# A change to a kernel

A Trainium2 kernel in raw Bass. Each change is traced through the code before it is run; then its result is given, and at the end why.

## The inputs

From the reference program:

~~~python
D_MODEL = 2048
BATCH = 1
SEQ = 256
DEPTH = 1
DEC_BATCH = 8
DEC_SEQ = 1
PAST_LEN = 2048
PAGE_SIZE = 128
F32 = jnp.float32
HEAD_DIM = 128
RET_HEADS = D_MODEL // (2 * HEAD_DIM)
NSA_HEADS = D_MODEL // (2 * HEAD_DIM)
NSA_KV_HEADS = 2
RET_W = RET_HEADS * HEAD_DIM
NSA_W = NSA_HEADS * HEAD_DIM
KV_W = NSA_KV_HEADS * HEAD_DIM
MIX_W = RET_W + NSA_W
RET_CHUNK = 128
RET_ROPE_THETA = 10000.0
ROPE_THETA = 500000.0
ROT_DIM = HEAD_DIM // 4
CMP_BLOCK = 64
SEL_TOPK = 16
WINDOW = 512
WIN_Q_BLOCK = 128
SEL_Q_BLOCK = 64
N_GROUPS = 4
EXPERTS_PER_GROUP = 8
N_EXPERTS = N_GROUPS * EXPERTS_PER_GROUP
EXPERT_TOPK = 2
D_EXPERT = 512
MOE_BLOCK = 128
LN_EPS = 1e-5
GN_EPS = 1e-5
NEG = -1e30
DEEPNORM_ALPHA = (2 * DEPTH) ** 0.25
DEEPNORM_BETA = (8 * DEPTH) ** -0.25
SPLITS = (RET_W, RET_W, RET_W, RET_W, NSA_W, KV_W, KV_W, KV_W, KV_W, KV_W, KV_W, NSA_HEADS * 3)
IN_W = sum(SPLITS)
kernel_name = 'retnet_nsa_hymba_hmoe_deepnorm_step'
~~~

The reference program's inputs, by name, type and shape:

~~~text
x_prompt: float32 [1, 256, 2048]
x_sample: float32 [8, 1, 2048]
cache_cmp_k: float32 [1, 160, 128, 2, 128]
cache_cmp_v: float32 [1, 160, 128, 2, 128]
cache_sel_k: float32 [1, 160, 128, 2, 128]
cache_sel_v: float32 [1, 160, 128, 2, 128]
cache_win_k: float32 [1, 8, 512, 2, 128]
cache_win_v: float32 [1, 8, 512, 2, 128]
state_ret: float32 [1, 8, 8, 128, 128]
page_table: int32 [8, 16]
w_in: float32 [1, 2048, 6680]
w_cmp_k: float32 [1, 64, 128]
w_cmp_v: float32 [1, 64, 128]
ret_gn_g: float32 [1, 1024]
w_o: float32 [1, 2048, 2048]
ln1_g: float32 [1, 2048]
ln1_b: float32 [1, 2048]
w_group: float32 [1, 2048, 4]
b_group: float32 [1, 4]
w_expert: float32 [1, 2048, 32]
b_expert: float32 [1, 32]
w_gate: float32 [1, 32, 2048, 512]
w_up: float32 [1, 32, 2048, 512]
w_down: float32 [1, 32, 512, 2048]
ln2_g: float32 [1, 2048]
ln2_b: float32 [1, 2048]
~~~

## The kernel

This version passes the check below. Parts that the changes do not touch are left out, as marked.

~~~python
from contextlib import ExitStack
import numpy as np
import concourse.bass as bass
from concourse import mybir
F32 = mybir.dt.float32
I32 = mybir.dt.int32
ALU = mybir.AluOpType
F32R = mybir.dt.float32r
ACT = mybir.ActivationFunctionType
AX_X = mybir.AxisListType.X
P = 128
D = 2048
KT = D // P
NP_TOK, NS_TOK = 256, 8
T = NP_TOK + NS_TOK
TOK = ((0, 128), (128, 128), (256, 8))
DH = 128
H = 8
KV = 2
# ... lines 20 to 24 left out
CHUNK = 512
# ... lines 26 to 30 left out
NG, EPG, NE, DE = 4, 8, 32, 512
BS = 64
NOVER = 2 * T // BS
NB = NE + NOVER
FAR = 65536.0
SCALE = DH ** -0.5
ALPHA = 2.0 ** 0.25
# ... lines 38 to 44 left out
def _layout(parts):
    at, places = 0, {}
# ... lines 47 to 53 left out
def constants():
# ... lines 55 to 61 left out
    (cr, sr), (cn, sn) = _rope_table(places, DH, 10000.0), _rope_table(places, DH // 4, 500000.0)
    twice = lambda t: np.concatenate([t.T, t.T], 0)
    crossed = np.concatenate([sr.T, -sr.T], 0)
    half = np.arange(16)
# ... lines 66 to 80 left out
    last = slot == BS - 1
# ... lines 82 to 98 left out
    row = np.arange(64)
# ... lines 100 to 114 left out
class Counter:
    def __init__(self, eng, sem):
        self.eng, self.sem, self.base, self.k, self.i, self.per = eng, sem, 0, 0, None, 0
    def enter(self, i, per):
        self.base, self.k, self.i, self.per = self.base + self.k, 0, i, per
    def leave(self, turns):
        assert self.k == self.per, (self.k, self.per)
        self.base, self.k, self.i = self.base + self.per * turns, 0, None
    def value(self):
        return self.base + self.k if self.i is None else self.i * self.per + (self.base + self.k)
    def link(self, ins):
        ins.then_inc(self.sem, 1)
        self.k += 1
        self.eng.wait_ge(self.sem, self.value())
class Memory:
    pass
def view(base, first, *dims):
    v = base[:, first:first + int(np.prod(dims))]
    if len(dims) == 1:
        return v
    names = "abcd"[:len(dims)]
    return v.rearrange(f"p ({' '.join(names)}) -> p {' '.join(names)}", **dict(zip(names, dims)))
class Taker:
    def __init__(self, base, first, end):
        self.base, self.at, self.end = base, first, end
    def __call__(self, *dims):
        v = view(self.base, self.at, *dims)
        self.at += int(np.prod(dims))
        assert self.at <= self.end, (self.at, self.end)
        return v
RING, PROJ = 0, 20480
WORK = PROJ + 2 * IN_W
KVC = WORK + 7168
CONST = KVC + 1024
MISC = CONST + 3200
XT0 = 47816
END = XT0 + KT * T
KEEP = 850
SLOT = 4 * CHUNK
# ... lines 154 to 160 stand in the diff
    c + 2 * DH * r for r in range(4) for c in (RQ, RK, RV, RG))
N_TILES = 2 * len(GROUP_COLS)
Q_TILE, R_TILE = 12, 20
FRONT_SLOTS = 6
G_Q, G_RQ, G_RK, G_KV5, G_KVW, G_RV, G_RG = range(7)
N_WIN = 6
def phase_f(nc, a, o, m, sem):
    arena, ps, ft, cst = m.arena, m.ps, m.xt, m.cst
    _, CP = constants()[0]
    c_ = lambda n, r=P: cst[0:r, CP[n][0]:CP[n][0] + CP[n][1]]
    ident = c_("ident")
    take = Taker(arena, 0, KVC)
    ring = take(FRONT_SLOTS, KT, DH)
    x = take(KT, T)
    gath, wsl = take(16, KV * DH), take(16, DH)
    wrep = take(2, DH)
    w_gl, gl_sb = take(KT, 32), take(T)
    tok = take(6, 2, KV * DH)
    cw = take(2, 2, KV * DH)
    kt, ck_t, v_t = take(2, KV, T), take(KV, T), take(2, NP_TOK)
# ... lines 181 to 184 left out
    mx, nm, sm, rc = (take(2, 2, 3) for _ in range(4))
# ... lines 186 to 193 left out
    stats, agg, rstd = take(2, 2, 6), take(2, 2, 2), take(2, 2)
    gn_t = take(H)
    page_of, half_of, gather_row, eighth = (take(n).bitcast(I32) for n in (2, 8, 8, NS_TOK))
    s_t, rows = m.s_t, m.rows
# ... lines 198 to 203 left out
    S = {n: sem(n) for n in names.split()}
# ... lines 205 to 214 left out
    with nc.Block() as block:
        @block.sync
        def _(sp):
            for part in (0, 1):
                sp.dma_start(x[:, 8 * part:8 * part + 8, :],
                             a["x_t"].rearrange("p (k t) -> p k t", k=KT)[:, 8 * part:8 * part + 8, :]).then_inc(loaded[part], 16)
            for n in range(N_TILES):
                if n >= FRONT_SLOTS:
                    sp.wait_ge(S["tile_done"], n - FRONT_SLOTS + 1)
                col = GROUP_COLS[n // 2] + DH * (n % 2)
                sp.dma_start(ring[:, n % FRONT_SLOTS], w_in[:, :, col:col + DH]).then_inc(w_full[n % FRONT_SLOTS], 16)
            sp.wait_ge(S["gath_free"], 17)
            sp.wait_ge(S["wsl_free"], 9)
# ... lines 228 to 230 left out
        def _(pool):
            pool.memset(zero, 0.0).then_inc(S["zero_ready"], 1)
            pool.memset(w_gl, 0.0).then_inc(S["zero_ready"], 1)
            for g in (0, 1):
                src = a["page_table"][4 * g:4 * g + 4, :].rearrange("s n -> (s n)").unsqueeze(1).unsqueeze(2)
                pool.dma_start(page_of[:, g:g + 1], src.broadcast_to([64, 2, 1])).then_inc(S["rows_in"], 16)
# ... lines 237 to 243 left out
            for kind in (0, 1):
                for quarter in range(4):
                    pool.wait_ge(S["wsl_free"], 4 * kind + quarter + 1)
                    pool.dma_start(wsl, a[("w_cmp_k", "w_cmp_v")[kind]][quarter * 16:quarter * 16 + 16, :]
                                   .unsqueeze(0).broadcast_to([P, 16, DH])).then_inc(S["wsl_in"], 16)
# ... lines 249 to 264 left out
        def _(act):
# ... lines 266 to 268 left out
            act.dma_start(w_gl[:, :, 0:NGL], a["w_gl"].rearrange("p (k n) -> p k n", k=KT)).then_inc(S["gl_in"], 16)
# ... lines 270 to 277 left out
            def tok_out(p):
                act.wait_ge(S["k_tok"], p + 1)
                A.copy(tok[:, p], ps[:, 2 + p % 2, :].rearrange("p (t c) -> p t c", t=2)).then_inc(S["tok_in"], 1)
# ... lines 281 to 284 left out
            def take_tile(n):
                act.wait_ge(S["tile_done"], n + 1)
                bank = ps[:, n % 2, 0:T]
                if n < 4:
                    A.copy(kt[:, n // 2, n % 2], bank).then_inc(S["a_free"], 1)
                elif n < 6:
                    A.copy(ck_t[:, n % 2], bank).then_inc(S["a_free"], 1)
                elif n < Q_TILE:
# ... lines 293 to 295 left out
                    A.copy(v_t[:, n % 2], bank[:, 0:NP_TOK]).then_inc(S["a_free"], 1)
                elif n < R_TILE:
# ... lines 298 to 300 left out
                    A.copy(q_t[:, i % 3], bank).then_inc(S["a_free"], 1)
                else:
                    r, j = (n - R_TILE) // 8, (n - R_TILE) % 8
                    h = 2 * r + j % 2
                    if j in (4, 5):
# ... lines 306 to 308 left out
                        A.copy(rv_t[:, j % 2], bank[:, 0:NP_TOK]).then_inc(S["a_free"], 1)
                    elif j in (6, 7):
# ... lines 311 to 313 left out
                        A.activation(rg_t[:, j % 2], bank[:, 0:NP_TOK], ACT.Silu).then_inc(S["a_free"], 1)
# ... lines 315 to 323 left out
            def retained(h):
# ... lines 325 to 327 left out
                A.activation(k_dec[:, u], ps[:, 2 + u, 256:512].rearrange("p (t d) -> p t d", t=2), ACT.Copy,
                             scale=c_("k_dec")[:, h:h + 1]).then_inc(S["r_kv"], 1)
            for n in range(N_TILES + 3):
# ... lines 331 to 336 left out
                if n == 10:
                    act.wait_ge(S["c4_ready"], 1)
                    A.copy(kc4, ps[:, 4, 0:8].rearrange("p (k b) -> p k b", k=KV))
                    A.copy(vc4[0:4, :], ps[0:4, 4, 256:512]).then_inc(S["c4_in"], 1)
                if n == 12:
                    act.wait_ge(S["gl_done"], 1)
                    A.copy(gl_sb, ps[:, 4, 0:T]).then_inc(S["gl_ev"], 1)
                if n == 13:
                    act.wait_ge(S["gl_fold"], 1)
                    A.activation(gates, ps[:, 5, 0:64].rearrange("p (t c) -> p t c", t=2)[:, :, 0:NGL], ACT.Sigmoid)
                    A.activation(gate_s[0:NS_TOK], ps[0:NS_TOK, 5, 64:64 + NGL], ACT.Sigmoid).then_inc(S["gates_in"], 1)
                    act.wait_ge(S["gates_in"], 1)
                    act.dma_start(m.ps_g, gate_s[0:NS_TOK]).then_inc(S["gate_out"], 16)
# ... lines 350 to 353 left out
                if Q_TILE + 3 <= n < R_TILE + 3:
                    act.wait_ge(S["n_pt"], n - Q_TILE - 2)
                    A.copy(prob_t[:, 0:512], ps[:, 4, :]).then_inc(S["a_pt"], 1)
# ... lines 357 to 362 left out
                if Q_TILE + 3 <= n < R_TILE + 3:
                    i = n - Q_TILE - 3
                    act.wait_ge(S["n_o"], i + 1)
                    A.copy(ft[:, H + i, 0:NP_TOK], ps[:, 7, 0:NP_TOK]).then_inc(S["n_out"], 1)
                if n >= R_TILE + 6:
                    r, j = (n - R_TILE) // 8, (n - R_TILE) % 8
                    if j in (6, 7):
                        h = 2 * r + j - 6
                        act.wait_ge(S["r_var"], h + 1)
                        A.activation(rstd[:, h % 2], agg[:, h % 2, :, 1], ACT.Sqrt, bias=c_("eps")).then_inc(S["r_std"], 1)
            act.wait_ge(S["s_rows"], 1)
            A.copy(rows[0:64, 0:3, :], ps[0:64, 2, 0:384].rearrange("p (g d) -> p g d", g=3))
            A.copy(rows[0:32, 3, :], ps[0:32, 2, 384:512]).then_inc(S["s_rows_in"], 1)
            act.wait_ge(S["s_rows_in"], 1)
            act.dma_start(m.ps_v.rearrange("s (h d) -> (s h) d", d=DH), rows[0:64, 0, :]).then_inc(S["s_kept"], 16)
            act.dma_start(m.kv5_d.rearrange("s x d -> (s x) d"), rows[0:64, 2, :]).then_inc(S["s_kept"], 16)
            act.dma_start(m.kvw_d.rearrange("s x d -> (s x) d"), rows[0:32, 3, :]).then_inc(S["s_kept"], 16)
# ... lines 380 to 388 left out
        def _(v):
# ... lines 390 to 398 left out
            def rope_full(n):
# ... lines 400 to 404 left out
                bank = ps[:, n % 2, 0:T]
# ... lines 406 to 408 left out
                v.sem_inc(S["v_free"], 1)
                v.tensor_tensor(by_head(G_RK if is_k else G_RQ)[:, h], r_tmp[0][:, NP_TOK:T], r_tmp[1][:, NP_TOK:T], ALU.add)
                done.link(v.tensor_tensor(out[:, 0:NP_TOK], r_tmp[0][:, 0:NP_TOK], r_tmp[1][:, 0:NP_TOK], ALU.add))
                v.sem_inc(S["r_k" if is_k else "r_q"], 1)
# ... lines 413 to 425 left out
            def shares(i):
# ... lines 427 to 438 left out
                v.sem_inc(S["n_prob"], 1)
            def masked(h):
                v.wait_ge(S["r_tr"], h + 1)
                v.tensor_tensor(att[:, h % 2], ps[:, 4 + h % 2, 0:256].rearrange("p (c i) -> p c i", c=2),
                                c_("dmask")[:, h * P:(h + 1) * P].unsqueeze(1).broadcast_to([P, 2, P]), ALU.mult).then_inc(S["r_attd"], 1)
# ... lines 444 to 448 left out
            def normed(h):
                u = h % 2
                v.wait_ge(S["r_o"], h + 1)
                bank = ps[:, 4 + u]
# ... lines 453 to 457 left out
                v.bn_aggr(agg[:, u, 1], stats[:, u, 1]).then_inc(S["r_var"], 1)
# ... lines 459 to 461 left out
                v.tensor_scalar(o_n[:, u, 1], o1[:, u], agg[:, u, 1, 0:1], rstd[:, u, 1:2], ALU.subtract, ALU.mult).then_inc(S["r_on"], 1)
# ... lines 463 to 540 left out
        def _(pe):
            def half(n, part):
# ... lines 543 to 559 left out
            def to_rows(n, src):
# ... lines 561 to 563 left out
                for t in (0, 1):
                    at = t * 256 + kv * P
# ... lines 566 to 738 left out
def phase_s(nc, a, o, m, sem):
    arena, ps, xt, ident, tr = m.arena, m.ps, m.xt, m.cst[:, 0:P], m.s_t
    (_, CP), (_, CS), _ = constants()
# ... lines 742 to 757 left out
    stats, agg, std = w(6), w(2), w(1)
# ... lines 759 to 773 left out
    S = {n: sem(n) for n in names.split()}
# ... lines 775 to 777 left out
    with nc.Block() as block:
        @block.sync
        def _(sp):
# ... lines 781 to 807 left out
        def _(pool):
# ... lines 809 to 820 left out
        def _(act):
# ... lines 822 to 831 left out
            def exps(h):
                act.wait_ge(S["s_nm"], h + 1)
                A.activation(prob[:, h, :], prob[:, h, :], ACT.Exp, bias=nm[:, h, 0:1], accum_out=sums[:, h, 0:1])
                A.activation(probw[:, h, :], probw[:, h, :], ACT.Exp, bias=nm[:, h, 1:2], accum_out=sums[:, h, 1:2]).then_inc(S["s_exp"], 1)
            def turned_probs(h):
                act.wait_ge(S["s_pt"], h + 1)
                A.copy(pt[:, h], ps[:, h, :].rearrange("p (j r) -> p j r", j=4)).then_inc(S["s_pt_a"], 1)
            def keep_out(q):
                act.wait_ge(S["s_vst"], 2 * q + 2)
                A.copy(outs[:, 2 * q:2 * q + 2, :], ps[:, 4 + q, :].rearrange("p (b d) -> p b d", b=2)).then_inc(S["s_out_a"], 1)
            for i in range(2 * NS_TOK):
                if i >= 2:
                    act.wait_ge(S["s_scored"], i - 1)
                for c in range(5):
                    n = 5 * i + c
                    act.wait_ge(S["s_turned"], n + 1)
                    A.copy(keys_t[:, i % 2, c], ps[:, 5 + n % 3, :]).then_inc(S["s_keys"], 1)
                if i == 2:
                    act.wait_ge(S["s_cmax"], 1)
                    A.activation(prob_c[0:64, :], prob_c[0:64, :], ACT.Exp, bias=cn[0:64], accum_out=csum[0:64]).then_inc(S["s_cexp"], 1)
# ... lines 852 to 858 left out
            A.activation(std[0:64, :], agg[0:64, 1:2], ACT.Sqrt, bias=m.cst[0:64, CP["eps"][0]:CP["eps"][0] + 1]).then_inc(S["s_std"], 1)
            turned_probs(1)
            act.wait_ge(S["s_ft"], 1)
            A.copy(xt[:, 0:H, NP_TOK:T], ps[:, 2, 256:320].rearrange("p (s h) -> p h s", h=H)).then_inc(S["s_ftin"], 1)
            keep_out(2)
            act.wait_ge(S["s_ot"], 1)
            A.copy(xt[:, H:2 * H, NP_TOK:T], ps[:, 0, 0:64].rearrange("p (s h) -> p h s", h=H)).then_inc(S["s_fin"], 1)
# ... lines 866 to 868 left out
        def _(v):
# ... lines 870 to 975 left out
            v.bn_aggr(agg[0:64, :], stats[0:64, :]).then_inc(S["s_var"], 1)
# ... lines 977 to 985 left out
        def _(pe):
            id64 = ident[0:64, 0:64]
            def turns(i):
                b, kv = i // 2, i % 2
                for c in range(5):
# ... lines 991 to 997 left out
                    for j in range(4):
                        rows = pages[b % 4][:, 4 * c + j, :] if c < 4 else windows[:, b % N_WIN, j * KV * DH:(j + 1) * KV * DH]
# ... lines 1000 to 1018 left out
            def turn_peaks(h):
# ... lines 1020 to 1022 left out
                pe.transpose(ps[0:2, 3, 0:P], mx[:, h, :], ident).then_inc(S["s_mxt"], 1)
            def turn_back(h):
# ... lines 1025 to 1027 left out
                pe.transpose(ps[:, 3, 404:406], m_row[0:2, :], ident[0:2, 0:2]).then_inc(S["s_back"], 1)
# ... lines 1029 to 1041 left out
            def values(b):
                h, u, i = b // 4, b % 4, NS_TOK + b
                cols = slice((b % 2) * 256, (b % 2) * 256 + 256)
                if b == 0:
                    pe.wait_ge(S["s_keys"], 10 * NS_TOK)
# ... lines 1047 to 1059 left out
            def fold(q):
                pe.wait_ge(S["s_out_v" if q % 2 else "s_out_a"], q // 2 + 1)
                for b in (2 * q, 2 * q + 1):
                    for kv in range(KV):
                        at = 8 * b + 4 * kv
# ... lines 1065 to 1071 left out
            for i in range(2 * NS_TOK + 1):
                if i < 2 * NS_TOK:
                    turns(i)
                if i == 1:
# ... lines 1076 to 1081 left out
                    for h in (0, 1):
                        for br, new in ((0, [sk[:, 4 + kv, 4 * h:4 * h + 4] for kv in range(KV)]), (1, [wk[:, kv, 4 * h:4 * h + 4] for kv in range(KV)])):
                            at = 256 + 8 * h + 4 * br
# ... lines 1085 to 1113 left out
            pe.transpose(ps[0:64, 2, 0:DH], ot_r, ident).then_inc(S["s_or"], 1)
# ... lines 1115 to 1121 left out
            fold(0)
            values(5)
            fold(1)
            values(6)
            values(7)
            fold(2)
            fold(3).then_inc(S["s_ot"], 1)
def phase_m(nc, a, o, m, sem):
    arena, ps, xt = m.arena, m.ps, m.xt
    _, _, (cr, CR) = constants()
    r_ = lambda n, r=P: m.cr[0:r, CR[n][0]:CR[n][0] + CR[n][1]]
# ... lines 1133 to 1158 stand in the diff
    slot_of = [big(3, P), big(3, P)]
    rows_of = [big(3, 2 * NB), big(3, 2 * NB)]
    big = Taker(arena, XT0, END)
    xs = big(KT, BS)
    hb = big(DE)
    hs = big(DE // P, BS)
# ... lines 1165 to 1172 stand in the diff
    fills = [0] * NSLOT
    w_o = a["w_o"].rearrange("(k p) n -> p k n", p=P)
    wg = a["w_gate"].rearrange("e (p k) f -> e p k f", p=P)
    wu = a["w_up"].rearrange("e (p k) f -> e p k f", p=P)
    wd = a["w_down"].rearrange("e (k p) f -> e p k f", p=P)
    y_halves = m.y_d.rearrange("t (a c) -> (t a) c", a=2)
    n_wo = 16
    spare = [s for s in range(NSLOT) if s not in ((n_wo + 12 * NE) % NSLOT, (n_wo + 12 * NE + 1) % NSLOT)]
    def chunk_slot(e, j):
        c = n_wo + 12 * e + j
# ... lines 1183 to 1189 left out
    ln2 = [ring[:, s] for s in ln2_slot]
    y_at = [[ring[:, spare[12 - 6 + 3 * k + t]] for t in range(3)] for k in (0, 1)]
    with nc.Block() as block:
        def extra(eng):
            eng.wait_ge(S["c_idx"], 2)
            return eng.value_load(m.over[0:1, NOVER:NOVER + 1], min_val=0, max_val=NOVER)
        @block.sync
        def _(sp):
            def weights(e, eid, j):
                s, _ = chunk_slot(e, j)
                if j < 8:
                    src = (wg, wu)[j % 2][eid, :, 4 * (j // 2):4 * (j // 2) + 4, :]
                    sp.dma_start(ring[:, s].rearrange("p (k f) -> p k f", k=4), src).then_inc(full[s], 16)
# ... lines 1203 to 1211 stand in the diff
                    if c >= NSLOT:
                        sp.wait_ge(S["used"], c - NSLOT + 1)
                    weights(e, e, j)
            for k, name in enumerate(("ln2_g", "ln2_b")):
                sp.wait_ge(S["used"], n_wo + 12 * NE + k - NSLOT + 1)
                sp.dma_start(ln2[k], a[name].broadcast_to([P, D])).then_inc(S["f_ln"], 16)
            n_over = extra(sp)
            for i in range(NOVER):
                with sp.If(n_over > i):
                    eid = sp.value_load(m.over[0:1, i:i + 1], min_val=0, max_val=NE - 1)
                    sp.wait_ge(S["used"], n_wo + 12 * (NE + i))
                    for j in range(12):
                        weights(NE + i, eid, j)
            sp.wait_ge(S["d_ys"], n_over * 16 + 16 * NE)
            for t, (t0, n) in enumerate(TOK):
                for k in (0, 1):
                    sp.dma_start(y_at[k][t][0:n, :], m.y_d[k * T + t0:k * T + t0 + n, :]).then_inc(S[f"f_y{t}"], 16)
            sp.wait_ge(S["f_st"], 48)
        @block.gpsimd
        def _(pool):
# ... lines 1232 to 1236 left out
            def scatter(e, index):
                pool.wait_ge(S["d_ye"], e + 1)
                pool.indirect_dma_start(
                    out=y_halves, out_offset=bass.IndirectOffsetOnAxis(ap=index, axis=0), in_=ye, in_offset=None,
                    bounds_check=4 * T + 1, oob_is_err=False).then_inc(S["d_ys"], 16)
            pool.wait_ge(S["c_idx"], 1)
            pool.wait_ge(S["c_hst"], 48)
            gather(0, m.src[0:BS, 0:1])
            gather(1, m.src[0:BS, 1:2])
            for e in range(NE):
                if e + 2 < NE:
                    pool.wait_ge(S["d_xt"], e + 1)
                    gather(e + 2, m.src[0:BS, e + 2:e + 3])
                scatter(e, m.dst[:, e:e + 1])
            n_over = extra(pool)
            for i in range(NOVER):
                with pool.If(n_over > i):
                    pool.wait_ge(S["d_xt"], NE + i)
                    gather(NE + i, m.src[0:BS, NE + i:NE + i + 1])
                    scatter(NE + i, m.dst[:, NE + i:NE + i + 1])
# ... lines 1257 to 1279 stand in the diff
            A.activation(sel, sel, ACT.Exp).then_inc(S["c_exp"], 1)
            act.wait_ge(S["c_idx"], 1)
            def expert(e):
                act.wait_ge(S["used"], n_wo + 12 * e + 8)
                A.activation(hb[BS:P, :], ps[0:BS, 0, :], ACT.Silu).then_inc(S["d_sil"], 1)
                act.wait_ge(S["d_ht"], e + 1)
                A.copy(hs, ps[:, 1, 0:4 * BS].rearrange("p (k s) -> p k s", s=BS)).then_inc(S["d_hs"], 1)
                act.wait_ge(S["used"], n_wo + 12 * e + 12)
                if e:
                    act.wait_ge(S["d_ys"], 16 * e)
                bank = 4 + 2 * (e % 2)
# ... lines 1291 to 1296 stand in the diff
                with act.If(n_over > i):
                    expert(NE + i)
            for t, (_, n) in enumerate(TOK):
                act.wait_ge(S["f_mv"], t + 1)
                A.activation(rstd[0:n, t:t + 1], agg[0:n, t, 1:2], ACT.Sqrt, bias=r_("eps", n)).then_inc(S["f_std"], 1)
            for t, (t0, n) in enumerate(TOK):
                act.wait_ge(S["f_o"], t + 1)
                dst = o["y_s"].rearrange("a b d -> (a b) d") if t == 2 else o["y_p"][0, t0:t0 + n, :]
                act.dma_start(dst, h[0:n, t, :]).then_inc(S["f_st"], 16)
# ... lines 1306 to 1340 stand in the diff
            def first_max(out, vals, top, desc, n):
                done.link(v.tensor_reduce(top, vals, AX_X, ALU.max))
                done.link(v.tensor_tensor(out, vals, b3(top, n), ALU.is_equal))
                done.link(v.tensor_tensor(out, out, desc.unsqueeze(1).broadcast_to([P, 3, n]), ALU.mult))
                done.link(v.tensor_reduce(tm, out, AX_X, ALU.max))
                done.link(v.tensor_tensor(out, out, b3(tm, n), ALU.is_equal))
            first_max(goh, gl, gm, r_("desc4"), NG)
            v.tensor_tensor(pg, gl, b3(gm, NG), ALU.subtract).then_inc(S["c_gx"], 1)
            e4 = lg[:, :, NG:].rearrange("p t (g e) -> p t g e", g=NG)
            for t in range(3):
                last = v.tensor_tensor(el[:, t], e4[:, t], goh[:, t].unsqueeze(2).broadcast_to([P, NG, EPG]), ALU.mult)
# ... lines 1352 to 1356 left out
            v.tensor_tensor(sel, sel, b3(em, EPG), ALU.subtract).then_inc(S["c_sub"], 1)
            v.wait_ge(S["c_exp"], 2)
# ... lines 1359 to 1375 left out
            v.tensor_tensor(sums[:, 1], sums[:, 0], both[:, 2], ALU.add).then_inc(S["c_e"], 1)
# ... lines 1377 to 1385 left out
            v.wait_ge(S["c_cum"], 1)
# ... lines 1387 to 1390 left out
            v.tensor_copy(nb_w[0:NE, :], nb_t[0:NE, :].broadcast_to([NE, P])).then_inc(S["c_nb"], 1)
# ... lines 1392 to 1402 left out
            v.wait_ge(S["c_bs"], 1)
# ... lines 1404 to 1417 left out
            last.then_inc(S["c_rows"], 1)
            v.wait_ge(S["c_tab"], 1)
            rows = ps[:, 7, 0:NB]
            v.tensor_scalar(dst_f, rows, 2.0, r_("half2"), ALU.mult, ALU.add)
            done.link(v.tensor_scalar(none_f, rows, 0.0, r_("none_dst"), ALU.is_equal, ALU.mult))
            done.link(v.tensor_tensor(dst_f, dst_f, none_f, ALU.add))
            v.tensor_copy(m.dst, dst_f)
            done.link(v.tensor_scalar(none_f, rows, 0.0, r_("none_src"), ALU.is_equal, ALU.mult))
            done.link(v.scalar_tensor_tensor(none_f, rows, -1.0, none_f, ALU.add, ALU.add))
            done.link(v.tensor_scalar(src_f, rows, T + 0.5, -float(T), ALU.is_gt, ALU.mult))
            done.link(v.tensor_tensor(src_f, src_f, none_f, ALU.add))
            v.tensor_copy(m.gate, ps[:, 7, NB:2 * NB])
            v.tensor_copy(m.src, src_f).then_inc(S["c_idx"], 1)
            done.link(v.tensor_tensor(endb, base, nb_rep, ALU.add))
            done.link(v.tensor_tensor(ge[0:1], endb[0:1].unsqueeze(1).broadcast_to([1, NOVER, NE]),
                                      r_("over", 1).unsqueeze(2).broadcast_to([1, NOVER, NE]), ALU.is_le))
            done.link(v.tensor_reduce(over_f[0:1, 0:NOVER], ge[0:1], AX_X, ALU.add))
            done.link(v.tensor_scalar(over_f[0:1, 0:NOVER], over_f[0:1, 0:NOVER], float(NE - 1), None, ALU.min))
            done.link(v.tensor_copy(over_f[0:1, NOVER:NOVER + 1], endb[0:1, NE - 1:NE]))
# ... lines 1437 to 1451 stand in the diff
            n_over = extra(v)
            for i in range(NOVER):
                with v.If(n_over > i):
                    turned(NE + i)
                    expert(NE + i)
            v.wait_ge(S["f_ln"], 32)
            for t, (_, n) in enumerate(TOK):
                v.wait_ge(S[f"f_y{t}"], 32)
                for k in (0, 1):
                    done.link(v.tensor_tensor(h[0:n, t], h[0:n, t], y_at[k][t][0:n, :], ALU.add))
# ... lines 1462 to 1468 stand in the diff
                done.link(v.scalar_tensor_tensor(h[0:n, t], h[0:n, t], agg[0:n, t, 0:1], ln2[0][0:n, :], ALU.subtract, ALU.mult))
# ... lines 1470 to 1502 stand in the diff
                pe.matmul(ps[:, 5, 32 * t:32 * t + 32], r_("before"), both[:, t], start=True, stop=(t == 0))
                if t:
                    pe.matmul(ps[:, 5, 32 * t:32 * t + 32], r_("ones"), both[:, 0] if t == 1 else sums[:, 0], start=False, stop=True)
            pe.matmul(ps[0:NE, 6, 0:1], sums[:, 1], r_("ones")[:, 0:1], start=True, stop=True)
            pe.matmul(ps[:, 6, 32:64], r_("ones"), sums[:, 1], start=True, stop=True).then_inc(S["c_cum"], 1)
            pe.wait_ge(S["c_nb"], 1)
            pe.matmul(ps[:, 6, 64:96], nb_w[0:NE, :], r_("lt32", NE), start=True, stop=True).then_inc(S["c_bs"], 1)
            pe.wait_ge(S["c_rows"], 1)
            for k in (0, 1):
                for t in range(3):
                    last = pe.matmul(ps[:, 7, 0:2 * NB], slot_of[k][:, t], rows_of[k][:, t],
                                     start=(k == 0 and t == 0), stop=(k == 1 and t == 2))
            last.then_inc(S["c_tab"], 1)
            id64 = ident[0:BS, 0:BS]
            def turn_tokens(e):
                pe.wait_ge(d_xg[e % 2], 16 * (e // 2 + 1))
                rows = xg[0:BS, e % 2].rearrange("s (p k) -> s k p", k=KT)
                for k in range(KT):
                    last = pe.transpose(ps[:, 2 + k // 8, (k % 8) * BS:(k % 8 + 1) * BS], rows[:, k, :], id64)
                last.then_inc(S["d_xt"], 1)
            def expert(e, ahead):
                pe.wait_ge(S["d_xs"], e + 1)
                if e:
                    pe.wait_ge(S["d_hb"], e)
                for i in range(4):
                    slots = []
                    for j in (2 * i, 2 * i + 1):
                        s, filled = chunk_slot(e, j)
                        pe.wait_ge(full[s], filled)
# ... lines 1532 to 1536 left out
                    for u in (0, 1):
                        last[u].then_inc(S["used"], 1)
                if ahead:
                    turn_tokens(e + 1)
                pe.wait_ge(S["d_hb"], e + 1)
                for f in range(4):
                    last = pe.transpose(ps[:, 1, f * BS:(f + 1) * BS], hb[BS:P, f * P:(f + 1) * P], ident[BS:P, BS:P])
                last.then_inc(S["d_ht"], 1)
                pe.wait_ge(S["d_hs"], e + 1)
                if e >= 2:
                    pe.wait_ge(S["d_ye"], e - 1)
                for f in range(4):
                    s, filled = chunk_slot(e, 8 + f)
                    pe.wait_ge(full[s], filled)
# ... lines 1551 to 1553 left out
                    last.then_inc(S["used"], 1)
# ... lines 1555 to 1562 left out
def trunk(nc, a, o, upto=9):
    with ExitStack() as ctx:
        m = Memory()
        keep_t = ctx.enter_context(nc.sbuf_tensor("keep", [P, KEEP], F32))
        m.arena = ctx.enter_context(nc.sbuf_tensor("arena", [P, END], F32))
        m.ps = ctx.enter_context(nc.psum_tensor("ps", [P, 8, 512], F32))
        def sem(name):
            return ctx.enter_context(nc.semaphore(name))
        def dram(name, shape, dt=F32):
            return nc.dram_tensor(name, shape, dt).ap()
        m.xt = view(m.arena, XT0, KT, T)
# ... lines 1574 to 1576 left out
        m.s_t, m.rows = m.small(7, 64), m.small(4, DH)
# ... lines 1578 to 1589 left out
        m.cr = keep(constants()[2][0].shape[1])
# ... lines 1591 to 1608 left out
def host_layout(i):
    f = np.ascontiguousarray
    i = {k: np.asarray(v) for k, v in i.items()}
    (cp, _), (cs, _), (cr, _) = constants()
# ... lines 1613 to 1616 left out
    half = np.tile(4 * (p % 2) + q, (1, 2)).astype(np.int32)
# ... lines 1618 to 1628 left out
        "w_r": tiles(np.concatenate([i["w_group"][0], i["w_expert"][0]], 1)),
# ... lines 1630 to 1643 left out
~~~

## The check

Each version is built for the chip and then run in the instruction-level simulator with its race detector on. The run must end, and the outputs must be finite and agree with the reference within bounds. A version can fail by a data race, a semaphore race, a deadlock, NaN or inf, wrong values, a read of memory that it has not written, or a refusal by the build. The simulator fills memory that was never written with NaN and refuses most reads of bytes that still belong to an earlier tile.

## Change 1, to the kernel above

~~~diff
--- before.py
+++ after.py
@@ -154,7 +154,7 @@
 NSLOT = 17
 H0 = NSLOT * SLOT
 LN0 = H0 + 3 * D
-WR0 = LN0 + 2 * D
+WR0 = LN0 + KT * T
 TMP0 = WR0 + KT * (NG + NE)
 KV_COLS = (SK, WK, CK, CV, SV, WV)
 GROUP_COLS = KV_COLS + tuple(NQ + 2 * DH * r for r in range(4)) + tuple(
@@ -1133,26 +1133,31 @@
     ident = r_("ident")
     ring = view(arena, 0, NSLOT, SLOT)
     h = view(arena, H0, 3, D)
-    ln = view(arena, LN0, 2, D)
+    ht = view(arena, LN0, KT, T)
     xg = view(arena, LN0, 2, D)
     w_r = view(arena, WR0, KT, NG + NE)
-    ht = xt
+    n_lg = NG + NE
     sm = Taker(arena, TMP0, XT0)
-    smp = sm(KT, 32)
-    stats, agg, rstd = sm(3, 4, 6), sm(3, 2), sm(3)
-    bias, lg = sm(NG + NE), sm(3, NG + NE)
+    agg, rstd, shift = sm(3, 2), sm(3), sm(3)
+    gb_x = sm(2, KT)
+    ln1 = view(arena, sm.at, 2, D // 2)
+    stats = sm(3, KT, 6)
+    gb_r, cols = sm(2, KT), sm(2)
+    spread, lg_t = sm(2, n_lg), sm(T)
+    ge = sm(NOVER, NE)
+    gb_in, diag = view(ge.rearrange("p a b -> p (a b)"), 0, P), view(ge.rearrange("p a b -> p (a b)"), P, 2, n_lg)
+    bias, lg = sm(n_lg), sm(3, n_lg)
     gm, gs, tm, goh, pg = sm(3), sm(3), sm(3), sm(3, NG), sm(3, NG)
     el, sel = sm(3, NG, EPG), sm(3, EPG)
     em, es, m1, m2 = sm(3), sm(3), sm(3), sm(3)
     oh = [sm(3, EPG), sm(3, EPG)]
     e12 = [sm(3, NG, EPG), sm(3, NG, EPG)]
     both, sums = sm(3, NE), sm(2, NE)
-    nb_t, nb_w, base, endb = sm(1), sm(P), sm(NE), sm(NE)
+    nb_t, nb_w, base, endb = sm(1), lg_t[:, 0:P], sm(NE), sm(NE)
     nb_rep = sm(NE)
     prod = sm(3, NE)
     rank, turn, eid, ovb, more, blk = (sm(2, 3) for _ in range(6))
     gate_w = sm(2, 3)
-    ge = sm(NOVER, NE)
     over_f = sm(NOVER + 1)
     dst_f, src_f, none_f = sm(NB), sm(NB), sm(NB)
     big = Taker(arena, XT0, END)
@@ -1165,8 +1170,8 @@
     ye = big(D // 2)
     cur = big(2).bitcast(I32)
     names = (
-        "c_in c_x c_smp c_acc c_mv c_std c_h c_hst c_ht c_hti c_lg c_gx c_sub c_exp c_e c_cum c_nb c_bs c_rows c_tab c_idx "
-        "used d_xt d_xs d_sil d_hb d_ht d_hs d_ye d_ys d_seen f_ln f_y0 f_y1 f_y2 f_mv f_std f_o f_st ")
+        "c_in c_x c_gbt c_gb c_bcol c_gw c_cols c_diag c_spread c_hp c_tr c_rows_in c_lt c_lt_in c_mv c_std c_h c_hst c_lg c_gx c_sub c_exp c_e c_cum c_nb c_bs c_rows c_tab c_idx "
+        "used d_xt d_xs d_sil d_hb d_ht d_hs d_ye d_ys d_seen d_ln d_ln_free f_ln f_y0 f_y1 f_y2 f_mv f_std f_o f_st ")
     S = {n: sem(n) for n in names.split()}
     full = [sem(f"full{j}") for j in range(NSLOT)]
     d_xg = [sem("d_xg0"), sem("d_xg1")]
@@ -1203,9 +1208,7 @@
                 else:
                     sp.dma_start(ring[:, s], wd[eid, :, j - 8, :]).then_inc(full[s], 16)
             for c in range(n_wo):
-                n4, q = c // 4, c % 4
-                sp.dma_start(ring[:, c].rearrange("p (k n) -> p k n", k=4),
-                             w_o[:, 4 * q:4 * q + 4, n4 * CHUNK:(n4 + 1) * CHUNK]).then_inc(full[c], 16)
+                sp.dma_start(ring[:, c].rearrange("p (k n) -> p k n", k=KT), w_o[:, :, c * P:(c + 1) * P]).then_inc(full[c], 16)
             for e in range(NE):
                 for j in range(12):
                     c = n_wo + 12 * e + j
@@ -1257,23 +1260,30 @@
         @block.scalar
         def _(act):
             A = nc.scalar
+            for part in range(4):
+                act.dma_start(ht[:, 4 * part:4 * part + 4, :],
+                              a["x_t"].rearrange("p (k t) -> p k t", k=KT)[:, 4 * part:4 * part + 4, :]).then_inc(S["c_x"], 16)
+                if part == 0:
+                    act.dma_start(m.cr, a["const_r"]).then_inc(S["c_in"], 16)
+                    act.dma_start(w_r, a["w_r"].rearrange("p (k n) -> p k n", k=KT)).then_inc(S["c_in"], 16)
+                    for j, name in enumerate(("ln1_g", "ln1_b")):
+                        act.dma_start(gb_in[KT * j:KT * j + KT, :], a[name].rearrange("a (k p) -> (a k) p", p=P)).then_inc(S["c_in"], 16)
+                        act.dma_start(gb_x[:, j, :], a[name].rearrange("a (p k) -> p (a k)", p=P)).then_inc(S["c_in"], 16)
+                    act.dma_start(bias, a["b_r"].broadcast_to([P, n_lg])).then_inc(S["c_in"], 16)
+            for n in range(KT):
+                act.wait_ge(S["c_tr"], n + 1)
+                cols_n = slice(n * P, (n + 1) * P)
+                A.copy(h[:, 0:2, cols_n], ps[:, 2 + n % 2, 0:2 * P].rearrange("p (t c) -> p t c", t=2))
+                A.copy(h[0:NS_TOK, 2, cols_n], ps[0:NS_TOK, 2 + n % 2, 2 * P:3 * P]).then_inc(S["c_rows_in"], 1)
+            act.wait_ge(S["c_lt"], 1)
+            A.copy(lg_t[0:n_lg, :], ps[0:n_lg, 4, 0:T]).then_inc(S["c_lt_in"], 1)
+            act.wait_ge(S["c_mv"], 1)
+            A.activation(rstd, agg[:, :, 1], ACT.Sqrt, bias=r_("eps")).then_inc(S["c_std"], 1)
+            act.wait_ge(S["c_h"], 1)
             for t, (t0, n) in enumerate(TOK):
-                act.dma_start(h[0:n, t, :], a["x"][t0:t0 + n, :]).then_inc(S["c_x"], 16)
-            act.dma_start(m.cr, a["const_r"]).then_inc(S["c_in"], 16)
-            act.dma_start(w_r, a["w_r"].rearrange("p (k n) -> p k n", k=KT)).then_inc(S["c_in"], 16)
-            act.dma_start(bias, a["b_r"].broadcast_to([P, NG + NE])).then_inc(S["c_in"], 16)
-            act.dma_start(ln[:, 0, :], a["ln1_g"].broadcast_to([P, D])).then_inc(S["c_in"], 16)
-            act.dma_start(ln[:, 1, :], a["ln1_b"].broadcast_to([P, D])).then_inc(S["c_in"], 16)
-            act.wait_ge(S["c_in"], 80)
-            for t, (_, n) in enumerate(TOK):
-                act.wait_ge(S["c_mv"], t + 1)
-                A.activation(rstd[0:n, t:t + 1], agg[0:n, t, 1:2], ACT.Sqrt, bias=r_("eps", n)).then_inc(S["c_std"], 1)
-            for t, (t0, n) in enumerate(TOK):
-                act.wait_ge(S["c_h"], t + 1)
+                A.activation(h[0:n, t], h[0:n, t], ACT.Identity, bias=shift[0:n, t:t + 1], scale=rstd[0:n, t:t + 1]).then_inc(S["c_h"], 1)
+                act.wait_ge(S["c_h"], t + 2)
                 act.dma_start(m.h_d[t0:t0 + n, :], h[0:n, t, :]).then_inc(S["c_hst"], 16)
-            for k in range(KT):
-                act.wait_ge(S["c_ht"], k + 1)
-                A.copy(ht[:, k, :], ps[:, k % 2, 0:T]).then_inc(S["c_hti"], 1)
             act.wait_ge(S["c_gx"], 1)
             A.activation(pg, pg, ACT.Exp).then_inc(S["c_exp"], 1)
             act.wait_ge(S["c_sub"], 1)
@@ -1291,6 +1301,10 @@
                 A.activation(ye.rearrange("p (a c) -> p a c", a=2), ps[:, bank:bank + 2, :], ACT.Copy,
                              scale=m.gate[:, e:e + 1]).then_inc(S["d_ye"], 1)
             for e in range(NE):
+                if e in (1, 3):
+                    act.wait_ge(S["d_ln_free"], e // 2 + 1)
+                    for j, name in enumerate(("ln1_g", "ln1_b")):
+                        act.dma_start(ln1[:, j, :], a[name][:, e // 2 * D // 2:(e // 2 + 1) * D // 2].broadcast_to([P, D // 2])).then_inc(S["d_ln"], 16)
                 expert(e)
             n_over = extra(act)
             for i in range(NOVER):
@@ -1306,35 +1320,49 @@
         @block.vector
         def _(v):
             done = m.dve
-            done.link(v.memset(smp, 0.0))
-            v.tensor_copy(smp[:, :, 0:NS_TOK], xt[:, :, NP_TOK:T]).then_inc(S["c_smp"], 1)
-            v.wait_ge(S["c_x"], 48)
-            for n4 in range(4):
-                v.wait_ge(S["used"], 4 * (n4 + 1))
-                cols = slice(n4 * CHUNK, (n4 + 1) * CHUNK)
-                row, bank = h[0:NS_TOK, 2, cols], 3 * (n4 % 2) + 2
-                done.link(v.scalar_tensor_tensor(row, row, ALPHA, ps[0:NS_TOK, bank, :], ALU.mult, ALU.add))
-                for t in (0, 1):
-                    v.scalar_tensor_tensor(h[:, t, cols], h[:, t, cols], ALPHA, ps[:, 3 * (n4 % 2) + t, :], ALU.mult, ALU.add)
-                for j in (1, 2):
-                    done.link(v.tensor_tensor(row, ps[32 * j:32 * j + NS_TOK, bank, :], row, ALU.add))
-                v.tensor_tensor(row, ps[96:96 + NS_TOK, bank, :], row, ALU.add).then_inc(S["c_acc"], 1)
-                v.wait_ge(S["c_acc"], n4 + 1)
-                for t, (_, n) in enumerate(TOK):
-                    last = v.bn_stats(stats[0:n, t, n4, :], h[0:n, t, cols])
-            done.link(last)
-            v.wait_ge(S["c_in"], 80)
+            done.link(v.memset(agg, 1.0))
+            v.wait_ge(S["c_in"], 112)
+            v.wait_ge(S["c_gbt"], 1)
+            done.link(v.tensor_copy(gb_r.rearrange("p j k -> p (j k)"), ps[:, 5, 0:2 * KT]))
+            v.sem_inc(S["c_gb"], 1)
+            v.wait_ge(S["c_bcol"], 1)
+            v.tensor_tensor(w_r, w_r, gb_r[:, 0].unsqueeze(2).broadcast_to([P, KT, n_lg]), ALU.mult).then_inc(S["c_gw"], 1)
+            v.wait_ge(S["c_cols"], 1)
+            done.link(v.tensor_copy(cols[0:n_lg, :], ps[0:n_lg, 5, 64:66]))
+            for j in (0, 1):
+                last = v.tensor_scalar(diag[0:n_lg, j], ident[0:n_lg, 0:n_lg], cols[0:n_lg, j:j + 1], None, ALU.mult)
+            last.then_inc(S["c_diag"], 1)
+            v.wait_ge(S["c_spread"], 1)
+            v.tensor_copy(spread[:, 0], ps[:, 5, 128:128 + n_lg])
+            v.tensor_tensor(spread[:, 1], ps[:, 5, 128 + n_lg:128 + 2 * n_lg], bias, ALU.add)
+            def row_stats(n):
+                v.wait_ge(S["c_rows_in"], n + 1)
+                for t, (_, rows) in enumerate(TOK):
+                    last = v.bn_stats(stats[0:rows, t, n, :], h[0:rows, t, n * P:(n + 1) * P])
+                return last
+            for n in range(KT):
+                if n % 4 == 0:
+                    v.wait_ge(S["c_x"], 16 * (n // 4 + 1))
+                v.wait_ge(S["used"], n + 1)
+                v.scalar_tensor_tensor(ht[:, n, :], ht[:, n, :], ALPHA, ps[:, n % 2, 0:T], ALU.mult, ALU.add).then_inc(S["c_hp"], 1)
+                if n >= 2:
+                    row_stats(n - 2)
+            row_stats(KT - 2)
+            done.link(row_stats(KT - 1))
             for t, (_, n) in enumerate(TOK):
-                v.bn_aggr(agg[0:n, t, :], stats[0:n, t].rearrange("p a b -> p (a b)")).then_inc(S["c_mv"], 1)
-            for t, (_, n) in enumerate(TOK):
-                v.wait_ge(S["c_std"], t + 1)
-                done.link(v.reciprocal(rstd[0:n, t:t + 1], rstd[0:n, t:t + 1]))
-                done.link(v.scalar_tensor_tensor(h[0:n, t], h[0:n, t], agg[0:n, t, 0:1], ln[0:n, 0], ALU.subtract, ALU.mult))
-                v.scalar_tensor_tensor(h[0:n, t], h[0:n, t], rstd[0:n, t:t + 1], ln[0:n, 1], ALU.mult, ALU.add).then_inc(S["c_h"], 1)
+                last = v.bn_aggr(agg[0:n, t, :], stats[0:n, t].rearrange("p a b -> p (a b)"))
+            last.then_inc(S["c_mv"], 1)
             done.link(v.memset(lg, 0.0))
+            v.wait_ge(S["c_std"], 1)
+            done.link(v.reciprocal(rstd, rstd))
+            done.link(v.tensor_scalar(shift, agg[:, :, 0], -1.0, None, ALU.mult))
             v.wait_ge(S["c_lg"], 1)
             for t, (_, n) in enumerate(TOK):
-                last = v.tensor_tensor(lg[0:n, t], ps[0:n, 2 + t, 0:NG + NE], bias[0:n, :], ALU.add)
+                last = v.scalar_tensor_tensor(lg[0:n, t], spread[0:n, 0], shift[0:n, t:t + 1], ps[0:n, 5, t * n_lg:(t + 1) * n_lg], ALU.mult, ALU.add)
+            done.link(last)
+            v.tensor_tensor(shift, shift, rstd, ALU.mult).then_inc(S["c_h"], 1)
+            for t, (_, n) in enumerate(TOK):
+                last = v.scalar_tensor_tensor(lg[0:n, t], lg[0:n, t], rstd[0:n, t:t + 1], spread[0:n, 1], ALU.mult, ALU.add)
             done.link(last)
             gl = lg[:, :, 0:NG]
             b3 = lambda t, n: t.unsqueeze(2).broadcast_to([P, 3, n])
@@ -1437,15 +1465,26 @@
             v.tensor_copy(m.over[0:1, :], over_f[0:1, :]).then_inc(S["c_idx"], 1)
             def turned(e):
                 v.wait_ge(S["d_xt"], e + 1)
-                v.tensor_copy(xs.rearrange("p (a k) s -> p a (k s)", a=2), ps[:, 2:4, :]).then_inc(S["d_xs"], 1)
+                per_row = lambda j: gb_x[:, j].unsqueeze(2).broadcast_to([P, KT, BS])
+                turned_rows = ps[:, 2:4, :].rearrange("p a (k s) -> p (a k) s", s=BS)
+                done.link(v.tensor_tensor(xs, turned_rows, per_row(0), ALU.mult))
+                v.tensor_tensor(xs, xs, per_row(1), ALU.add).then_inc(S["d_xs"], 1)
             def expert(e):
                 v.wait_ge(S["d_sil"], e + 1)
                 v.tensor_tensor(hb[BS:P, :], hb[BS:P, :], ps[BS:P, 0, :], ALU.mult).then_inc(S["d_hb"], 1)
+            def residual(part):
+                half = slice(part * D // 2, (part + 1) * D // 2)
+                v.wait_ge(S["d_ln"], 32 * (part + 1))
+                v.wait_ge(S["c_hst"], 48)
+                for t, (_, n) in enumerate(TOK):
+                    done.link(v.scalar_tensor_tensor(h[0:n, t, half], h[0:n, t, half], ALPHA, ln1[0:n, 0], ALU.mult, ALU.mult))
+                    last = v.scalar_tensor_tensor(h[0:n, t, half], ln1[0:n, 1], ALPHA, h[0:n, t, half], ALU.mult, ALU.add)
+                last.then_inc(S["d_ln_free"], 1)
             turned(0)
-            v.wait_ge(S["c_hst"], 48)
-            for t, (_, n) in enumerate(TOK):
-                v.tensor_scalar(h[0:n, t], h[0:n, t], ALPHA, None, ALU.mult)
+            v.sem_inc(S["d_ln_free"], 1)
             for e in range(NE):
+                if e in (2, 4):
+                    residual(e // 2 - 1)
                 expert(e)
                 if e + 1 < NE:
                     turned(e + 1)
@@ -1462,7 +1501,7 @@
                 for c in range(4):
                     last = v.bn_stats(stats[0:n, t, c, :], h[0:n, t, c * CHUNK:(c + 1) * CHUNK])
                 done.link(last)
-                v.bn_aggr(agg[0:n, t, :], stats[0:n, t].rearrange("p a b -> p (a b)")).then_inc(S["f_mv"], 1)
+                v.bn_aggr(agg[0:n, t, :], stats[0:n, t, 0:4].rearrange("p a b -> p (a b)")).then_inc(S["f_mv"], 1)
             for t, (_, n) in enumerate(TOK):
                 v.wait_ge(S["f_std"], t + 1)
                 done.link(v.reciprocal(rstd[0:n, t:t + 1], rstd[0:n, t:t + 1]))
@@ -1470,33 +1509,46 @@
                 v.scalar_tensor_tensor(h[0:n, t], h[0:n, t], rstd[0:n, t:t + 1], ln2[1][0:n, :], ALU.mult, ALU.add).then_inc(S["f_o"], 1)
         @block.tensor
         def _(pe):
-            pe.wait_ge(S["c_smp"], 1)
-            for n4 in range(4):
-                if n4 >= 2:
-                    pe.wait_ge(S["c_acc"], n4 - 1)
-                for q in range(4):
-                    c = 4 * n4 + q
-                    pe.wait_ge(full[c], 16)
-                    for kk in range(4):
-                        for t, (t0, n) in enumerate(TOK[0:2]):
-                            pe.matmul(ps[0:n, 3 * (n4 % 2) + t, :], xt[:, 4 * q + kk, t0:t0 + n], ring[:, c, kk * CHUNK:(kk + 1) * CHUNK],
-                                      start=(q == 0 and kk == 0), stop=(q == 3 and kk == 3))
-                    for kk in range(4):
-                        last = pe.matmul(ps[32 * kk:32 * kk + 32, 3 * (n4 % 2) + 2, :], smp[:, 4 * q + kk, :], ring[:, c, kk * CHUNK:(kk + 1) * CHUNK],
-                                         start=(q == 0), stop=(q == 3))
-                    last.then_inc(S["used"], 1)
-            pe.wait_ge(S["c_in"], 80)
-            pe.wait_ge(S["c_h"], 3)
-            for k in range(KT):
-                if k >= 2:
-                    pe.wait_ge(S["c_hti"], k - 1)
-                for t, (t0, n) in enumerate(TOK):
-                    last = pe.transpose(ps[:, k % 2, t0:t0 + n], h[0:n, t, k * P:(k + 1) * P], ident[0:n, 0:n])
-                last.then_inc(S["c_ht"], 1)
-            pe.wait_ge(S["c_hti"], KT)
+            def spread_affine():
+                pe.wait_ge(S["c_in"], 112)
+                pe.transpose(ps[:, 5, 0:2 * KT], gb_in[0:2 * KT, :], ident[0:2 * KT, 0:2 * KT]).then_inc(S["c_gbt"], 1)
+                pe.wait_ge(S["c_gb"], 1)
+                for k in range(KT):
+                    last = pe.matmul(ps[0:n_lg, 5, 65:66], w_r[:, k, :], gb_r[:, 1, k:k + 1], start=(k == 0), stop=(k == KT - 1))
+                last.then_inc(S["c_bcol"], 1)
+                pe.wait_ge(S["c_gw"], 1)
+                for k in range(KT):
+                    last = pe.matmul(ps[0:n_lg, 5, 64:65], w_r[:, k, :], r_("ones")[:, 0:1], start=(k == 0), stop=(k == KT - 1))
+                last.then_inc(S["c_cols"], 1)
+                pe.wait_ge(S["c_diag"], 1)
+                for j in (0, 1):
+                    last = pe.matmul(ps[:, 5, 128 + j * n_lg:128 + (j + 1) * n_lg], r_("ones", n_lg), diag[0:n_lg, j], start=True, stop=True)
+                last.then_inc(S["c_spread"], 1)
+            def from_tile(n):
+                pe.wait_ge(S["c_hp"], n + 1)
+                if n >= 2:
+                    pe.wait_ge(S["c_rows_in"], n - 1)
+                for t, (t0, rows) in enumerate(TOK):
+                    last = pe.transpose(ps[0:rows, 2 + n % 2, t * P:(t + 1) * P], ht[:, n, t0:t0 + rows], ident)
+                last.then_inc(S["c_tr"], 1)
+                last = pe.matmul(ps[0:n_lg, 4, 0:T], w_r[:, n, :], ht[:, n, :], start=(n == 0), stop=(n == KT - 1))
+                if n == KT - 1:
+                    last.then_inc(S["c_lt"], 1)
+            for n in range(KT):
+                pe.wait_ge(full[n], 16)
+                if n >= 2:
+                    pe.wait_ge(S["c_hp"], n - 1)
+                for k in range(KT):
+                    last = pe.matmul(ps[:, n % 2, 0:T], ring[:, n, k * P:(k + 1) * P], xt[:, k, :], start=(k == 0), stop=(k == KT - 1))
+                    if k == 7 and n >= 1:
+                        if n == 1:
+                            spread_affine()
+                        from_tile(n - 1)
+                last.then_inc(S["used"], 1)
+            from_tile(KT - 1)
+            pe.wait_ge(S["c_lt_in"], 1)
             for t, (t0, n) in enumerate(TOK):
-                for k in range(KT):
-                    last = pe.matmul(ps[0:n, 2 + t, 0:NG + NE], ht[:, k, t0:t0 + n], w_r[:, k, :], start=(k == 0), stop=(k == KT - 1))
+                last = pe.matmul(ps[0:n, 5, t * n_lg:(t + 1) * n_lg], lg_t[0:n_lg, t0:t0 + n], ident[0:n_lg, 0:n_lg], start=True, stop=True)
             last.then_inc(S["c_lg"], 1)
             pe.wait_ge(S["c_e"], 1)
             for t in range(3):
~~~

### Trace

1. Hunks in order.
   - Layout: `WR0` moves by 128 columns.
   - Views: `ht` takes `LN0`; `ln1`, `gb_x`, `gb_r`, `cols`, `spread`, `lg_t`, `shift` are new; `ge` is shared with `gb_in`/`diag`; `nb_w` lies in `lg_t`.
   - Names: new semaphores such as `c_gbt`, `c_hp`, `c_tr`, `c_lt`, `d_ln`, `d_ln_free`.
   - SP: W_o is fetched as 16 column tiles.
   - ACT: four `ht` loads on `c_x`, seven loads on `c_in`, row copies from banks 2 and 3, logits from bank 4, normalisation on ACT, and `ln1` loads before experts 1 and 3.
   - DVE: affine folding, residual into `ht`, row statistics, logits, `turned` with affine, `residual`, final `bn_aggr` over four chunks.
   - PE: W_o into banks 0 and 1, `spread_affine` in bank 5, `from_tile` in banks 2, 3 and 4.

2. Addresses. `SLOT` = 2048, so `H0` = 17·2048 = 34816 and `LN0` = 34816+6144 = 40960. `WR0` = 40960+4224 = 45184 and `TMP0` = 45184+576 = 45760. `XT0` is 47816, leaving 2056 columns for `sm`.

3. Does `sm` fit?
   - `agg`, `rstd`, `shift`, `gb_x` take 6+3+3+32 = 44. `stats` makes 332, `gb_r` and `cols` 366, `spread` 438, `lg_t` 702, `ge` (8·32) 958.
   - `bias` and `lg` make 1102; `gm`..`pg` 1135; `el`, `sel` 1255; `em`..`m2` 1267; `oh` 1315; `e12` 1507; `both`, `sums` 1667.
   - `nb_t`, `base`, `endb` make 1732; `nb_rep` 1764; `prod` 1860; six `(2, 3)` 1896; `gate_w` 1902; `over_f` 1911; three NB=40 tiles 2031.
   - 2031 ≤ 2056, so the Taker assertion holds. `gb_in` plus `diag` need 128+72 = 200 of the 256 in `ge`.

4. `ln1 = view(arena, sm.at, 2, D // 2)` bypasses the Taker. It starts at 45760+44 = 45804 and ends at 45804+2048 = 47852. That is 36 columns past 47816. The second `big` Taker starts at `XT0`, and `xs = big(KT, BS)` is its first tile. So `ln1[:, 1, 988:1024]` is `xs[:, 0, 0:36]`. The arena reaches 52040, so no bounds refusal follows.

5. Is that overlap ordered? ACT before expert 1 waits only for `d_ln_free` ≥ 1, incremented after `turned(0)`, and then issues the DMA. DVE's `turned(1)` and `turned(2)` write `xs`, and PE reads it for expert 1, before `residual(0)` first waits for `d_ln` 32. Nothing ties the DMA to `turned(2)`, which also overwrites the `ln1_b` tail that `residual(0)` reads. This is a data race, late in the phase.

6. The first loads of the phase. ACT runs, for part 0 to 3, `act.dma_start(ht[:, 4 * part:4 * part + 4, :], ...).then_inc(S["c_x"], 16)`, with no wait between them. DVE runs `if n % 4 == 0: v.wait_ge(S["c_x"], 16 * (n // 4 + 1))`.
   - Trip 0: wait 16. Trip 4: wait 32. Trip 8: wait 48. Trip 12: wait 64.
   - Four DMAs may be in flight on one semaphore. Is value 16 a statement about part 0?
   - The Trainium skill, in its DMA page, says each participating engine adds its own +1, HWDGE completion is not FIFO per issuing engine, and two DMAs in flight on one semaphore let a multiple-of-16 wait pass before the earlier one has fully landed.
   - At the first wait, eight increments from part 0 and eight from part 1 can give 16 while eight engines of part 0 are outstanding. `scalar_tensor_tensor(ht[:, 0, :], ...)` then reads bytes that no wait covers.
   - `v.wait_ge(S["used"], n + 1)` orders only PE and the W_o tiles. `c_in` ≥ 112, waited earlier, covers the seven other loads on the same queue; part 0 comes before them in issue order. The suspicion stands for trips 0, 4 and 8; only 64 is a full count.

7. `c_in`: `m.cr`, `w_r`, two `gb_in`, two `gb_x`, `bias` are 7·16 = 112. Both DVE and PE wait for the full 112, so this closes. `c_hst` is also read only at 48.

8. W_o pipeline, bank n%2: PE for n ≥ 2 waits `c_hp` n−1, so DVE's read of tile n−2 has finished. For n = 15 it waits 14. `from_tile(n)` waits `c_hp` n+1, and for n ≥ 2 `c_rows_in` n−1, before reusing bank 2+n%2. At n = 1, k = 7, `from_tile(0)` writes banks 2 and 4 while the open group sits in bank 1; no zero region is shared. The logit group stays open alone in bank 4.

9. Bank 5: the transpose, column 65, column 64 and the two spreads alternate with DVE through `c_gbt`, `c_gb`, `c_bcol`, `c_gw`, `c_cols`, `c_diag`, `c_spread`. Column 64's start clears bits only after column 65's group ended. Could DVE's `spread` reads meet PE's later write of bank 5? PE first needs `c_lt_in`, behind `c_hp` 16 from later DVE instructions. Closed.

10. Deadlock: `spread_affine` sits before `from_tile(0)`. DVE handles it before its loop and needs only `c_in`, while PE tiles 0 and 1 need no DVE result until n = 2. ACT first waits for `c_tr`. No cycle appears.

11. `c_h`: DVE increments to 1, then ACT's activations reach 2, 3, 4, each awaited before its store. `d_ln_free` reaches 1 before `residual(0)` and 2 after it, so the second `ln1` load follows the reads of the first. `d_ln` waits 32 and 64 are full counts for gated pairs. `agg` is set to 1.0 before partial rows are aggregated, so `Sqrt` over all partitions reads written data.

12. The order of faults. The `c_x` wait of 16 comes at the head of the phase: three partial-count waits on a semaphore that four unordered DMAs raise. The `ln1`/`xs` overlap is certain but is met only around expert 1. The forecast is a semaphore race at `c_x`, with the data race over `xs` as the second candidate.

Verdict before the run: it fails with a semaphore race (chance of passing: 3 in 100).

### Result

The version failed with a semaphore race.

~~~text
SemaphoreRace: DVE (I-6491) waits for semaphore $113 c_x >= 32, which can be met by Activation (I-6045) (incremented it to 32) and also by Activation (I-6047) (incremented it to 64): on hardware the wait may pass after either.
~~~

## Trying a fix

Step 6: DVE's I-6491, c_x >= 32, is the n = 4 wait; Activation's I-6045 and I-6047 are likely parts 1 and 3. Each load needs its own semaphore. Step 4's ln1/xs overlap is mended too: ln1 starts at WR0, with gb_x moved behind it.

~~~diff
--- before.py
+++ after.py
@@ -1140,6 +1140,5 @@
     sm = Taker(arena, TMP0, XT0)
     agg, rstd, shift = sm(3, 2), sm(3), sm(3)
-    gb_x = sm(2, KT)
-    ln1 = view(arena, sm.at, 2, D // 2)
+    ln1 = view(arena, WR0, 2, D // 2)
     stats = sm(3, KT, 6)
     gb_r, cols = sm(2, KT), sm(2)
@@ -1161,4 +1160,5 @@
     over_f = sm(NOVER + 1)
     dst_f, src_f, none_f = sm(NB), sm(NB), sm(NB)
+    gb_x = sm(2, KT)
     big = Taker(arena, XT0, END)
     slot_of = [big(3, P), big(3, P)]
@@ -1171,5 +1171,5 @@
     cur = big(2).bitcast(I32)
     names = (
-        "c_in c_x c_gbt c_gb c_bcol c_gw c_cols c_diag c_spread c_hp c_tr c_rows_in c_lt c_lt_in c_mv c_std c_h c_hst c_lg c_gx c_sub c_exp c_e c_cum c_nb c_bs c_rows c_tab c_idx "
+        "c_in c_x0 c_x1 c_x2 c_x3 c_gbt c_gb c_bcol c_gw c_cols c_diag c_spread c_hp c_tr c_rows_in c_lt c_lt_in c_mv c_std c_h c_hst c_lg c_gx c_sub c_exp c_e c_cum c_nb c_bs c_rows c_tab c_idx "
         "used d_xt d_xs d_sil d_hb d_ht d_hs d_ye d_ys d_seen d_ln d_ln_free f_ln f_y0 f_y1 f_y2 f_mv f_std f_o f_st ")
     S = {n: sem(n) for n in names.split()}
@@ -1263,5 +1263,5 @@
             for part in range(4):
                 act.dma_start(ht[:, 4 * part:4 * part + 4, :],
-                              a["x_t"].rearrange("p (k t) -> p k t", k=KT)[:, 4 * part:4 * part + 4, :]).then_inc(S["c_x"], 16)
+                              a["x_t"].rearrange("p (k t) -> p k t", k=KT)[:, 4 * part:4 * part + 4, :]).then_inc(S[f"c_x{part}"], 16)
                 if part == 0:
                     act.dma_start(m.cr, a["const_r"]).then_inc(S["c_in"], 16)
@@ -1343,5 +1343,5 @@
             for n in range(KT):
                 if n % 4 == 0:
-                    v.wait_ge(S["c_x"], 16 * (n // 4 + 1))
+                    v.wait_ge(S[f"c_x{n // 4}"], 16)
                 v.wait_ge(S["used"], n + 1)
                 v.scalar_tensor_tensor(ht[:, n, :], ht[:, n, :], ALPHA, ps[:, n % 2, 0:T], ALU.mult, ALU.add).then_inc(S["c_hp"], 1)
~~~

Each c_x wait now counts one DMA's full 16. ln1 spans 45184 to 47232; w_r and the small tiles there are dead by its load. gb_x lies at 47759 to 47791, and sm still ends at 2031 of 2056. Three semaphores are added. The remaining risk is a left-out use of these columns or a fault further on; passing is likely. Chance of passing: 85 in 100.

The patched version deadlocked.

~~~text
DeadlockException: Deadlock detected!
simulate(): machine quiescent with 20 timeline(s) still parked — deadlock:
  core 0 I-11059: parked on SemWait { wait: SyncWait { sync_type: semaphore, id: 163, ant_name: Some("f_st"), wait_mode: sem_ge_imm, wait_value: Some(48), wait_reg: None }, receive_overhead_ns: 0 }
  core 0 I-11069: parked on SemWait { wait: SyncWait { sync_type: semaphore, id: 97, ant_name: Some("barrier_Pool_Activation_PE_DVE_SP_release"), wait_mode: sem_ge_imm, wait_value: Some(1), wait_reg: None }, receive_overhead_ns: 12 }
  core 0 I-11075: parked on SemWait { wait: SyncWait { sync_type: semaphore, id: 96, ant_name: Some("barrier_Pool_Activation_PE_DVE_SP_gather"), wait_mode: sem_ge_imm, wait_value: Some(4), wait_reg: None }, receive_overhead_ns: 8 }
[cut]
~~~

### A second try, on top of the first

The first fault is gone; another that it hid now shows. f_st >= 48 is the last SP wait, reached only after d_ys counted every scatter, so the experts are over and the final normalisation never stores. The message is cut; likely its missing part shows DVE on the counter m.dve. The change put done.link into turned, which DVE also calls under v.If(n_over > i). At build, all eight bodies add 1 to k; at run time only n_over of them increment the semaphore. The next link, the y_at add after f_y0, waits for a count that is 8 - n_over too high, so neither f_mv nor f_o comes. A repair needs a count that skipped bodies leave alone: a semaphore of turned, awaited at e + 1, as d_xs already counts. Other printed If bodies hold no link.

~~~diff
--- before.py
+++ after.py
@@ -1172,5 +1172,5 @@
     names = (
         "c_in c_x0 c_x1 c_x2 c_x3 c_gbt c_gb c_bcol c_gw c_cols c_diag c_spread c_hp c_tr c_rows_in c_lt c_lt_in c_mv c_std c_h c_hst c_lg c_gx c_sub c_exp c_e c_cum c_nb c_bs c_rows c_tab c_idx "
-        "used d_xt d_xs d_sil d_hb d_ht d_hs d_ye d_ys d_seen d_ln d_ln_free f_ln f_y0 f_y1 f_y2 f_mv f_std f_o f_st ")
+        "used d_xt d_xm d_xs d_sil d_hb d_ht d_hs d_ye d_ys d_seen d_ln d_ln_free f_ln f_y0 f_y1 f_y2 f_mv f_std f_o f_st ")
     S = {n: sem(n) for n in names.split()}
     full = [sem(f"full{j}") for j in range(NSLOT)]
@@ -1468,5 +1468,6 @@
                 per_row = lambda j: gb_x[:, j].unsqueeze(2).broadcast_to([P, KT, BS])
                 turned_rows = ps[:, 2:4, :].rearrange("p a (k s) -> p (a k) s", s=BS)
-                done.link(v.tensor_tensor(xs, turned_rows, per_row(0), ALU.mult))
+                v.tensor_tensor(xs, turned_rows, per_row(0), ALU.mult).then_inc(S["d_xm"], 1)
+                v.wait_ge(S["d_xm"], e + 1)
                 v.tensor_tensor(xs, xs, per_row(1), ALU.add).then_inc(S["d_xs"], 1)
             def expert(e):
~~~

Overflow bodies run as a prefix, so d_xm stands at exactly e + 1 after the multiply of turned(e), and the add still waits for xs. The links after the If blocks then count only instructions that always run. One semaphore is added. The risk is a fault in the final normalisation, which no run has reached yet, or wrong values; both seem less likely than a pass. Chance of passing: 87 in 100.

The patched version passed the check.

The run confirms that the deadlock is gone and that the race on `c_x` stays gone; the patched version was not run on a chip. The patch cures both faults and gives up no overlap: the wait on `d_xm` stands where the link stood. The move of `ln1` and `gb_x` was never tested alone, and no run reported the overlap with `xs`, so that hunk rests on the addresses.

## Why change 1 failed

The deciding rule is in the Trainium skill's DMA page: completion is not FIFO per issuing engine, and a multiple-of-16 wait on a semaphore shared by DMAs in flight can pass before the earlier one has landed. A chip could therefore let `scalar_tensor_tensor(ht[:, n, :], ...)` read `ht` columns before their load ends; not run. The version before change 1 waited for `c_x` at 48, the full total of three loads.

The second fault breaks a rule of `Counter`: `link` raises `k` when the kernel is built, while the semaphore rises only if the instruction runs, so after a skipped branch that holds a link, every later link waits for a count that is too high. Before change 1, `turned` held one `tensor_copy` that raised `d_xs`, and no link.

The trace in hindsight. The forecast was right for the first message. Step 6 decided it: partial-count waits on `c_x`, trip 4 with 32 among them. Of the three waits that step 6 suspects, the message names only the one for 32; it does not bear out the case at trip 0, which stands behind the full `c_in` wait. Step 10 has a false reason: PE does need DVE results before n = 2, since at n = 1, k = 7 `spread_affine` waits for `c_gb`, `c_gw` and `c_diag` and `from_tile(0)` waits for `c_hp` 1. DVE in turn needs `c_gbt`, `c_bcol`, `c_cols` and `c_spread` from PE, not `c_in` alone. These waits alternate and `used` 1 comes from tile 0, so they form no cycle.

The overlap of steps 4 and 5 was not reached by the first message. The patched version lacks it: `ln1` runs from `WR0`, 45184, to 47232.

Step 10 looked only at the front of the phase. It missed `done.link` inside `turned(NE + i)` under `v.If(n_over > i)`, which the first try did not mend either; its run then deadlocked.

To carry over. When a change splits one load into several DMAs on one semaphore, check that every wait asks for the total of all that may be in flight, or that each load has its own semaphore. When it adds a counted wait to a helper, check whether the helper is also called in a branch that may be skipped.
